# A change to a kernel

A Trainium2 kernel in Tile. Each change is traced through the code before it is run; then its result is given, and at the end why.

## The inputs

From the reference program:

~~~python
D_MODEL = 1024
BATCH = 1
SEQ = 512
DEPTH = 1
CONV_DIM = 512
CONV_WIDTH = 3
N_HEADS = 16
N_KV_HEADS = 4
HEAD_DIM = 64
GROUP = N_HEADS // N_KV_HEADS
CMP_LEN = 32
CMP_STRIDE = 16
CMP_HIDDEN = 256
SEL_LEN = 64
SEL_TOP = 16
WINDOW = 512
Q_BLOCK = 64
N_NSA_BRANCHES = 3
D_FF = -(-8 * D_MODEL // (3 * 256)) * 256
EPS = 1e-6
Q_COLS = N_HEADS * HEAD_DIM
KV_COLS = N_KV_HEADS * HEAD_DIM
IN_SIZES = (CONV_DIM, CONV_DIM, CONV_DIM, Q_COLS,
            KV_COLS, KV_COLS, KV_COLS, KV_COLS, KV_COLS, KV_COLS,
            N_NSA_BRANCHES * N_HEADS, D_MODEL, D_MODEL)
IN_COLS = sum(IN_SIZES)
kernel_name = "hybrid_shortconv_nsa_gated_merge"
_drawn_inputs = setup_inputs
def setup_inputs(seed: int = 0) -> dict:
    key = jax.random.key(seed)
    ks = jax.random.split(key, 20)
    L = DEPTH
    nrm = lambda k, shape, fan_in: jax.random.normal(k, shape, jnp.float32) * (fan_in ** -0.5)
    gain = lambda k, shape: 1.0 + 0.05 * jax.random.normal(k, shape, jnp.float32)
    return {
        "x": jax.random.normal(ks[0], (BATCH, SEQ, D_MODEL), jnp.float32),
        "w_in": nrm(ks[1], (L, D_MODEL, IN_COLS), D_MODEL),
        "conv_w": nrm(ks[2], (L, CONV_WIDTH, CONV_DIM), CONV_WIDTH),
        "w_conv_out": nrm(ks[3], (L, CONV_DIM, D_MODEL), CONV_DIM),
        "cmp_pos_k": 0.1 * jax.random.normal(ks[4], (L, CMP_LEN, HEAD_DIM), jnp.float32),
        "cmp_w1_k": nrm(ks[5], (L, CMP_LEN * HEAD_DIM, CMP_HIDDEN), CMP_LEN * HEAD_DIM),
        "cmp_w2_k": nrm(ks[6], (L, CMP_HIDDEN, HEAD_DIM), CMP_HIDDEN),
        "cmp_pos_v": 0.1 * jax.random.normal(ks[7], (L, CMP_LEN, HEAD_DIM), jnp.float32),
        "cmp_w1_v": nrm(ks[8], (L, CMP_LEN * HEAD_DIM, CMP_HIDDEN), CMP_LEN * HEAD_DIM),
        "cmp_w2_v": nrm(ks[9], (L, CMP_HIDDEN, HEAD_DIM), CMP_HIDDEN),
        "w_attn_out": nrm(ks[10], (L, Q_COLS, D_MODEL), Q_COLS),
        "w_o": nrm(ks[11], (L, D_MODEL, D_MODEL), D_MODEL),
        "g_mix": gain(ks[12], (L, D_MODEL)),
        "g_ffn": gain(ks[13], (L, D_MODEL)),
        "w_gate": nrm(ks[14], (L, D_MODEL, D_FF), D_MODEL),
        "w_up": nrm(ks[15], (L, D_MODEL, D_FF), D_MODEL),
        "w_down": nrm(ks[16], (L, D_FF, D_MODEL), D_FF),
        "g_final": gain(ks[17], (D_MODEL,)),
    }
def setup_inputs(seed=0):
    import zlib
    import numpy as np
    out = dict(_drawn_inputs(seed))
    spreads = {}
    factors = {'cmp_pos_k': 32.685, 'cmp_pos_v': 3.527}
    for name, (base, spread) in spreads.items():
        noise = np.random.default_rng([zlib.crc32(name.encode()), seed]).standard_normal(out[name].shape)
        drawn = base * np.exp(spread * noise) if base else spread * noise
        out[name] = __import__('jax').numpy.asarray(drawn.astype(out[name].dtype))
    for name, factor in factors.items():
        out[name] = (out[name] * factor).astype(out[name].dtype)
    return out
~~~

## The kernel

This version passes the check below. Lines that stand in the diff are not repeated here, as marked.

~~~python
from contextlib import ExitStack
import concourse.bass as bass
import concourse.tile as tile
from concourse import mybir
from concourse.masks import make_identity
F32 = mybir.dt.float32
F32R = mybir.dt.float32r
AF = mybir.ActivationFunctionType
ALU = mybir.AluOpType
PSUM = bass.MemoryType.PSUM
P = 128
S = 512
D = 1024
KD = D // P
NT = S // P
HD = 64
HEADS = 16
KVH = 4
NB = 32
L2 = 16
FT = 22
EPS = 1e-6
NEG = -1.0e30
GELU_C = 0.7978845608028654
GELU_A = 0.044715
def f(ap):
    return ap.bitcast(F32)
def body(tc, a):
    nc = tc.nc
    es = ExitStack()
    def pool(stack, **kw):
        return stack.enter_context(tc.tile_pool(**kw))
    base = pool(es, name="base", bufs=1, side="left")
    wp = pool(es, name="wp", bufs=3, side="left")
    def const(shape, name):
        return base.tile(shape, F32, name=name)
    gmix = const([P, KD], "gmix")
    convw = const([P, 4, 3], "convw")
    posd = [const([P, 2, L2], "posk"), const([P, 2, L2], "posv")]
    ident = const([P, P], "ident")
    tri = const([P, NT, P], "tri")
    cmsk = const([P, NT, NB], "cmsk")
# ... lines 43 to 61 stand in the diff
    def wchunk(src, n, eng=None):
        return split(load(src, n), n, eng)
    def mm3(ps, wh, wl, xh, xl, first, last):
        nc.tensor.matmul(ps, wh, xh, start=first, stop=False)
        nc.tensor.matmul(ps, wh, xl, start=False, stop=False)
        nc.tensor.matmul(ps, wl, xh, start=False, stop=last)
    def denseA(ps, w, xh, xl, nk=KD, off=0, cols=slice(0, S)):
        wh, wl = w
        for k in range(nk):
            c = slice(off + k * P, off + (k + 1) * P)
            mm3(ps, wh[:, c], wl[:, c], xh[:, k, cols], xl[:, k, cols],
                k == 0, k == nk - 1)
# ... lines 74 to 128 stand in the diff
    nc.gpsimd.memset(cmsk, 0.0)
    nc.gpsimd.affine_select(out=cmsk, in_=cmsk, pattern=[[P, NT], [-16, NB]],
                            compare_op=ALU.is_ge, fill=NEG, base=-31, channel_multiplier=1)
    blkH = [None, None]
    blkL = [None, None]
    def build_blocks(v):
        blk = ep.tile([P, L2, KVH, NB], F32, name="blk")
        nc.gpsimd.memset(blk[:, :, :, NB - 1:NB], 0.0)
        for ct in range(2):
            kc = ep.tile([P, S], F32, name="kc", bufs=2)
            nc.vector.tensor_tensor(kc, pc[2 * v + ct], rstdb, op=ALU.mult)
            for hp in range(2):
                rows = slice(hp * HD, (hp + 1) * HD)
                for lp in range(2):
                    s0 = kc[rows, lp:lp + 1]
                    src = bass.AP(tensor=s0.tensor, offset=s0.offset,
                                  ap=[s0.ap[0], [2, L2], [16, NB - 1]])
                    pos = posd[v][rows, lp, :].unsqueeze(2).to_broadcast([HD, L2, NB - 1])
                    nc.vector.tensor_tensor(
                        blk[lp * HD:(lp + 1) * HD, :, 2 * ct + hp, 0:NB - 1],
                        src, pos, op=ALU.add)
        bh = ep.tile([P, L2, KVH * NB], F32R, name="bh")
        bl = ep.tile([P, L2, KVH * NB], F32R, name="bl")
        bv = blk.rearrange("p l h n -> p l (h n)")
        nc.scalar.activation(bh, bv, AF.Copy)
        nc.vector.tensor_tensor(bl, bv, f(bh), op=ALU.subtract)
        blkH[v], blkL[v] = bh, bl
    hid = [None, None]
    def hidden(v, q):
        if q == 0:
            hid[v] = eps.tile([P, S], F32, name="acc")
        wh, wl = wchunk(a["w1"][v, q], 1024)
        for l in range(4):
            l2 = 4 * q + l
            c = slice(l * 256, (l + 1) * 256)
            o = hid[v][:, 0:256]
            bh, bl = blkH[v][:, l2], blkL[v][:, l2]
            nc.tensor.matmul(o, bh, wh[:, c], start=(l2 == 0), stop=False)
            nc.tensor.matmul(o, bh, wl[:, c], start=False, stop=False)
            nc.tensor.matmul(o, bl, wh[:, c], start=False, stop=(l2 == L2 - 1))
    def gelu_T(v):
        x = hid[v][:, 0:256]
        t = ep.tile([P, 256], F32, name="gt")
        nc.scalar.activation(t, x, AF.Square)
        nc.vector.tensor_scalar(t, t, GELU_A, 1.0, op0=ALU.mult, op1=ALU.add)
        nc.vector.tensor_tensor(t, x, t, op=ALU.mult)
        nc.scalar.activation(t, t, AF.Tanh, scale=GELU_C)
        g = ep.tile([P, 256], F32, name="gg")
        nc.vector.scalar_tensor_tensor(g, in0=t, scalar=1.0, in1=x, op0=ALU.add, op1=ALU.mult)
        ps = eps.tile([P, S], F32, name="acc")
        for c in range(2):
            nc.tensor.transpose(ps[:, c * P:(c + 1) * P], g[:, c * P:(c + 1) * P], ident)
        gh = ep.tile([P, 256], F32R, name="gh")
        gl = ep.tile([P, 256], F32R, name="gl")
        nc.scalar.activation(gh, ps[:, 0:256], AF.Copy)
        nc.vector.tensor_tensor(gl, ps[:, 0:256], f(gh), op=ALU.subtract)
        return gh, gl
    def k_cmp():
        gh, gl = gelu_T(0)
        wh, wl = wchunk(a["w2k"], 256, nc.vector)
        ps = eps.tile([P, S], F32, name="acc")
        o = ps[:, 0:P]
        for c in range(2):
# ... lines 192 to 200 stand in the diff
        ps = eps.tile([P, S], F32, name="acc")
        o = ps[:, 0:HD]
        for c in range(2):
            cc = slice(c * P, (c + 1) * P)
            wc_ = slice(c * HD, (c + 1) * HD)
            nc.tensor.matmul(o, gh[:, cc], wh[:, wc_], start=(c == 0), stop=False)
            nc.tensor.matmul(o, gh[:, cc], wl[:, wc_], start=False, stop=False)
            nc.tensor.matmul(o, gl[:, cc], wh[:, wc_], start=False, stop=(c == 1))
        for g in range(KVH):
            src = o[g * NB:(g + 1) * NB]
# ... lines 211 to 239 stand in the diff
                    nc.tensor.matmul(o, nH[:, k, ts_], wh[:, c], start=(k == 0), stop=False)
                    nc.tensor.matmul(o, nH[:, k, ts_], wl[:, c], start=False, stop=False)
# ... lines 242 to 282 stand in the diff
        ps = psA.tile([P, S], F32, name="acc")
        denseA(ps, w, nH, nL)
        q = ap_.tile([P, 2, S], F32R, name="q")
        lo, hi = slice(0, HD), slice(HD, P)
        nc.scalar.activation(q[lo, 0], ps[lo], AF.Copy)
        nc.scalar.activation(q[hi, 1], ps[hi], AF.Copy)
        nc.vector.tensor_tensor(q[hi, 0], ps[lo], f(q[lo, 0]), op=ALU.subtract)
# ... lines 290 to 319 stand in the diff
        qs = slice(i * P, (i + 1) * P)
        w = (i + 1) * P
        ncol = NB + 2 * w
        sm = ap_.tile([P, 2, 3], F32, name="sm")
        fac = ap_.tile([P, 2, 3], F32, name="fac")
        pts = []
        for h in range(2):
            ps = psS.tile([P, 3 * S], F32, name="sc")
            b0 = S - NB - 2 * P
            pieces = [(0, 288)]
            c0 = 288
            while c0 < ncol:
                n = min(512, ncol - c0)
                pieces.append((c0, n))
# ... lines 334 to 341 stand in the diff
            sv = ps[:, S - 2 * P:S - 2 * P + 2 * w].rearrange("p (j b c) -> p b j c", b=2, c=P)
            regs = [(0, NB), (NB, w), (NB + S, w)]
            nc.vector.tensor_tensor_reduce(
                out=pt[:, 0:NB], in0=ps[:, b0:b0 + NB], in1=cmsk[:, i], scale=1.0,
                scalar=-3.0e38, op0=ALU.add, op1=ALU.max, accum_out=mx[:, 0:1])
            for b in range(2):
                r0 = regs[b + 1][0]
                nc.vector.tensor_tensor_reduce(
# ... lines 350 to 359 stand in the diff
        nc.vector.reciprocal(fac, fac)
        gv = gates[:, i].rearrange("p (b h) -> p h b", h=HEADS)[:, 2 * pr:2 * pr + 2]
        nc.vector.tensor_tensor(fac, fac, gv, op=ALU.mult)
        for h in range(2):
            for b in range(3):
                r0, n = regs[b]
                nc.vector.tensor_scalar(pts[h][:, r0:r0 + n], pts[h][:, r0:r0 + n],
                                        fac[:, h, b:b + 1], None, op0=ALU.mult)
        av = psV.tile([P, 2 * P], F32, name="av")
# ... lines 369 to 376 stand in the diff
        nc.tensor.matmul(av, VC[:, g], th[0:NB, 0:256], start=True, stop=False)
        nc.tensor.matmul(av, VC[:, g], tl[0:NB, 0:256], start=False, stop=False)
        for j in range(i + 1):
            tp = psT.tile([P, S], F32, name="tp")
            for b in range(2):
                for h in range(2):
# ... lines 383 to 390 stand in the diff
                bs = slice(b * 256, (b + 1) * 256)
                nc.tensor.matmul(av, VT[:, j, b, g], th[:, bs], start=False, stop=False)
                nc.tensor.matmul(av, VT[:, j, b, g], tl[:, bs], start=False,
                                 stop=(j == i and b == 1))
        ol = ap_.tile([HD, 2 * P], F32, name="ol")
        nc.scalar.activation(ol, av[HD:P], AF.Copy)
        for h in range(2):
# ... lines 398 to 421 stand in the diff
    acc = pool(es, name="accp", bufs=8, space=PSUM, reuse_waits="tile")
    p2 = pool(pst, name="p2", bufs=1, side="left")
    mst = ExitStack()
# ... lines 425 to 468 stand in the diff
    def rms(t, nparts):
        nc.vector.tensor_reduce(st[:, t, 0:1], ssq[:, t, 0:nparts], axis=mybir.AxisListType.X,
                                op=ALU.add)
        nc.vector.tensor_scalar(st[:, t, 0:1], st[:, t, 0:1], 1.0 / D, EPS,
                                op0=ALU.mult, op1=ALU.add)
        nc.gpsimd.tensor_tensor(st[:, t, 1:2], st[:, t, 0:1], mhalf[:, 0:1], op=ALU.pow)
    def wo_evac(ps, c, t):
        cs = slice(c * 256, (c + 1) * 256)
        nc.vector.tensor_tensor(h1[:, t, cs], ps, h1[:, t, cs], op=ALU.add)
        jk = lp.tile([P, S], F32, name="jk", bufs=1)
        nc.scalar.activation(jk[:, 0:256], h1[:, t, cs], AF.Square, accum_out=ssq[:, t, c:c + 1])
    def wo_mm(ps, w, kh, t):
        wh, wl = w
        ts_ = slice(t * P, (t + 1) * P)
        for kk in range(4):
            k = 4 * kh + kk
            c = slice(kk * 256, (kk + 1) * 256)
            nc.tensor.matmul(ps, mH[:, k, ts_], wh[:, c], start=(k == 0), stop=False)
            nc.tensor.matmul(ps, mH[:, k, ts_], wl[:, c], start=False, stop=False)
            nc.tensor.matmul(ps, mL[:, k, ts_], wh[:, c], start=False, stop=(k == KD - 1))
    for c in range(4):
        ws = [wchunk(a["wo"][c, kh], 1024) for kh in range(2)]
        pss = [acc.tile([P, S], F32, name="acc") for _ in range(NT)]
        if c < 3:
            for kh in range(2):
                for t in range(NT):
                    wo_mm(pss[t][:, 0:256], ws[kh], kh, t)
            for t in range(NT):
                wo_evac(pss[t][:, 0:256], c, t)
        else:
            for t in range(NT):
                for kh in range(2):
                    wo_mm(pss[t][:, 0:256], ws[kh], kh, t)
                wo_evac(pss[t][:, 0:256], c, t)
    mst.close()
    oyst.close()
    fp = pool(es, name="fp", bufs=1, side="right")
    n2H = nH
    n2L = nL
    for t in range(NT):
        rms(t, 4)
        n2 = fp.tile([P, D], F32, name="n2", bufs=2)
        nc.vector.scalar_tensor_tensor(n2, in0=h1[:, t], scalar=st[:, t, 1:2], in1=gffn,
                                       op0=ALU.mult, op1=ALU.mult)
        for hf in range(2):
            ps = acc.tile([P, S], F32, name="acc")
            for kk in range(4):
                k = 4 * hf + kk
                nc.tensor.transpose(ps[:, kk * P:(kk + 1) * P], n2[:, k * P:(k + 1) * P], ident)
            pv = ps.rearrange("p (k c) -> p k c", c=P)
            ks_, ts_ = slice(4 * hf, 4 * hf + 4), slice(t * P, (t + 1) * P)
            nc.scalar.activation(n2H[:, ks_, ts_], pv, AF.Copy)
            nc.vector.tensor_tensor(n2L[:, ks_, ts_], pv, f(n2H[:, ks_, ts_]), op=ALU.subtract)
    aH = fp.tile([P, FT, S], F32R, name="aH")
    aL = fp.tile([P, FT, S], F32R, name="aL")
    for ft in range(FT):
        wg = wchunk(a["wg"][ft], 1024)
        wu = wchunk(a["wu"][ft], 1024)
        pg = acc.tile([P, S], F32, name="acc")
        pu = acc.tile([P, S], F32, name="acc")
        if ft == 0:
            for hf in range(2):
                cols = slice(hf * 256, (hf + 1) * 256)
                denseA(pg[:, cols], wg, n2H, n2L, cols=cols)
                denseA(pu[:, cols], wu, n2H, n2L, cols=cols)
        else:
            denseA(pg, wg, n2H, n2L)
            denseA(pu, wu, n2H, n2L)
        sg = fp.tile([P, S], F32, name="sg", bufs=2)
        nc.scalar.activation(sg, pg, AF.Silu)
        nc.vector.tensor_tensor(sg, pu, sg, op=ALU.mult)
        nc.scalar.activation(aH[:, ft], sg, AF.Copy)
        nc.vector.tensor_tensor(aL[:, ft], sg, f(aH[:, ft]), op=ALU.subtract)
    for n in range(2):
        cs = slice(n * 512, (n + 1) * 512)
        pss = [acc.tile([P, S], F32, name="acc") for _ in range(NT)]
        def wd_mm(w, fc, t):
            wh, wl = w
            ts_ = slice(t * P, (t + 1) * P)
            for ff in range(2):
                k = 2 * fc + ff
                c = slice(ff * 512, (ff + 1) * 512)
                nc.tensor.matmul(pss[t], aH[:, k, ts_], wh[:, c], start=(k == 0), stop=False)
                nc.tensor.matmul(pss[t], aH[:, k, ts_], wl[:, c], start=False, stop=False)
                nc.tensor.matmul(pss[t], aL[:, k, ts_], wh[:, c], start=False, stop=(k == FT - 1))
        for fc in range(FT // 2):
            w = wchunk(a["wd"][n, fc], 1024)
            for t in range(NT):
                wd_mm(w, fc, t)
        for t in range(NT):
            nc.vector.tensor_tensor(h1[:, t, cs], pss[t], h1[:, t, cs], op=ALU.add)
            jk = lp.tile([P, S], F32, name="jk", bufs=1)
            nc.scalar.activation(jk, h1[:, t, cs], AF.Square, accum_out=ssq[:, t, n:n + 1])
            if n == 1:
                rms(t, 2)
                nc.vector.scalar_tensor_tensor(h1[:, t], in0=h1[:, t], scalar=st[:, t, 1:2],
                                               in1=gfin, op0=ALU.mult, op1=ALU.mult)
                nc.sync.dma_start(a["out_0"][t], h1[:, t])
    es.close()
def layout(inp):
    import numpy as np
    c = np.ascontiguousarray
    w = inp["w_in"][0]
    def colblocks(m):
        k, n = m.shape
        return c(m.reshape(k // P, P, n // P, P).transpose(2, 1, 0, 3))
    x = inp["x"][0]
    o = {}
    o["x"] = c(x.reshape(NT, P, D))
    o["xT"] = c(x.T.reshape(KD, P, S))
    o["g_mix"] = c(inp["g_mix"][0].reshape(KD, P).T)
    o["conv_w"] = c(inp["conv_w"][0].reshape(3, 4, P).transpose(2, 1, 0))
    for n in "kv":
        p = inp["cmp_pos_" + n][0].reshape(L2, 2, HD).transpose(2, 1, 0)
        o["pos_" + n] = c(np.concatenate([p, p], 0))
    o["wc"] = c(w[:, 2560:3072].reshape(KD, P, 512))
# ... lines 585 to 591 stand in the diff
                           colblocks(w[:, 0:512])], 1))
    o["w1"] = c(np.stack([inp["cmp_w1_" + n][0].reshape(4, 4, P, 256).transpose(0, 2, 1, 3)
                          for n in "kv"]))
    k2 = inp["cmp_w2_k"][0].reshape(2, P, HD).transpose(1, 0, 2)
    o["w2k"] = c(np.concatenate([k2, k2], 2))
    o["w2v"] = c(inp["cmp_w2_v"][0].reshape(2, P, HD).transpose(1, 0, 2))
    o["wgc"] = colblocks(w[:, 4144:5168])
    o["wga"] = colblocks(w[:, 5168:6192])
    o["wco"] = c(colblocks(inp["w_conv_out"][0]).reshape(4, 2, P, 4 * P).transpose(0, 2, 1, 3))
    o["wao"] = colblocks(inp["w_attn_out"][0])
    o["wo"] = c(inp["w_o"][0].reshape(2, 4, P, 4, 256).transpose(3, 0, 2, 1, 4))
    o["g_ffn"] = c(inp["g_ffn"][0].reshape(1, D))
    o["g_final"] = c(inp["g_final"].reshape(1, D))
    o["wg"] = colblocks(inp["w_gate"][0])
    o["wu"] = colblocks(inp["w_up"][0])
    o["wd"] = c(inp["w_down"][0].reshape(FT // 2, 2, P, 2, 512).transpose(3, 0, 2, 1, 4))
    flat = {"wk", "wq", "wgc", "wga", "wao", "wg", "wu"}
    for n in flat:
        o[n] = o[n].reshape(o[n].shape[0], P, -1)
    o["wcv"] = o["wcv"].reshape(4, 3, P, 1024)
    o["w1"] = o["w1"].reshape(2, 4, P, 1024)
    o["w2k"] = o["w2k"].reshape(P, 256)
    o["w2v"] = o["w2v"].reshape(P, 128)
    o["wco"] = o["wco"].reshape(4, P, 1024)
    o["wo"] = o["wo"].reshape(4, 2, P, 1024)
    o["wd"] = o["wd"].reshape(2, FT // 2, P, 1024)
    return o
def kernel(**inputs):
    import numpy as np
    import concourse.bacc as bacc
    from concourse.bass_utils import run_bass_kernel_spmd
    arrays = layout({n: np.asarray(v) for n, v in inputs.items()})
    nc = bacc.Bacc("TRN2", target_bir_lowering=False, num_devices=1)
    a = {n: nc.dram_tensor(n, v.shape, mybir.dt.from_np(v.dtype), kind="ExternalInput").ap()
         for n, v in arrays.items()}
    a["out_0"] = nc.dram_tensor("out_0", (NT, P, D), F32, kind="ExternalOutput").ap()
    with tile.TileContext(nc) as tc:
        body(tc, a)
    r = run_bass_kernel_spmd(nc, [arrays], core_ids=[0])
    return r.results[0]["out_0"].reshape(1, S, D)
~~~

## The check

Each version is built for the chip and then run in the instruction-level simulator with its race detector on. The run must end, and the outputs must be finite and agree with the reference within bounds. A version can fail by a data race, a semaphore race, a deadlock, NaN or inf, wrong values, a read of memory that it has not written, or a refusal by the build. The simulator fills memory that was never written with NaN and refuses most reads of bytes that still belong to an earlier tile. Tile gives a tile its slot at its first write; tiles of one tag take their slots in the order in which the code first writes them, while other ready work may be reordered; a deadlock over slots is found when the kernel is built.

## Change 1, to the kernel above

~~~diff
--- before.py
+++ after.py
@@ -43,19 +43,24 @@
     gates = const([P, NT, 48], "gates")
     rstd = const([P, NT], "rstd")
     mhalf = const([P, NT], "mhalf")
-    gffn = const([P, D], "gffn")
-    gfin = const([P, D], "gfin")
+    rs8 = const([P, NT], "rs8")
+    nrs8 = const([P, NT], "nrs8")
+    rs2 = const([P, NT], "rs2")
+    rstdb = const([P, S], "rstdb")
+    warm = const([P, 1], "warm")
     nc.scalar.dma_start(gmix, a["g_mix"])
+    nc.vector.memset(warm, 0.0)
+    nc.scalar.activation(warm, warm, AF.Exp)
     make_identity(nc, ident)
     nc.gpsimd.memset(mhalf, -0.5)
     def load(src, n):
-        raw = wp.tile([P, 1120], F32, name="raw")
+        raw = wp.tile([P, 1024], F32, name="raw", bufs=2)
         nc.sync.dma_start(raw[:, :n], src)
         return raw
     def split(raw, n, eng=None):
         eng = eng or nc.gpsimd
-        h = wp.tile([P, 1120], F32R, name="wh")
-        l = wp.tile([P, 1120], F32R, name="wl")
+        h = wp.tile([P, 1024], F32R, name="wh")
+        l = wp.tile([P, 1024], F32R, name="wl")
         nc.scalar.activation(h[:, :n], raw[:, :n], AF.Copy)
         eng.tensor_tensor(l[:, :n], raw[:, :n], f(h[:, :n]), op=ALU.subtract)
         return h, l
@@ -74,55 +79,47 @@
     ntp = pool(es, name="ntp", bufs=1, side="left")
     nH = ntp.tile([P, KD, S], F32R, name="nH")
     nL = ntp.tile([P, KD, S], F32R, name="nL")
+    kvst = ExitStack()
+    kvp = pool(kvst, name="kvp", bufs=1, side="left")
+    KC = NB + 8 * P
+    KH = [kvp.tile([P, 2, KC], F32R, name=f"KH{i}") for i in range(2)]
+    KL = [kvp.tile([P, 2, KC], F32R, name=f"KL{i}") for i in range(2)]
+    VT = kvp.tile([P, NT, 2, KVH, P], F32R, name="VT")
+    VC = kvp.tile([NB, KVH, P], F32R, name="VC")
     est = ExitStack()
     ep = pool(est, name="ep", bufs=1, side="right")
     eps = pool(est, name="eps", bufs=8, space=PSUM)
-    xT = ep.tile([P, KD, S], F32, name="xT")
-    xgst = ExitStack()
-    xgp = pool(xgst, name="xgp", bufs=1, side="left")
-    xgH = xgp.tile([P, KD, S], F32R, name="xgH")
-    xgL = xgp.tile([P, KD, S], F32R, name="xgL")
+    ss = ep.tile([P, NT], F32, name="ss")
     pc = [eps.tile([P, S], F32, name="acc") for _ in range(4)]
     for k in range(KD):
-        nc.sync.dma_start(xT[:, k], a["xT"][k])
+        xT = ep.tile([P, S], F32, name="xT", bufs=4)
+        nc.sync.dma_start(xT, a["xT"][k])
         raw = load(a["wc"][k], 512)
-        nc.scalar.activation(xgH[:, k], xT[:, k], AF.Copy, scale=gmix[:, k:k + 1])
-        nc.vector.scalar_tensor_tensor(xgL[:, k], in0=xT[:, k], scalar=gmix[:, k:k + 1],
-                                       in1=f(xgH[:, k]), op0=ALU.mult, op1=ALU.subtract)
+        nc.scalar.activation(nH[:, k], xT, AF.Copy, scale=gmix[:, k:k + 1])
+        nc.vector.scalar_tensor_tensor(nL[:, k], in0=xT, scalar=gmix[:, k:k + 1],
+                                       in1=f(nH[:, k]), op0=ALU.mult, op1=ALU.subtract)
         wh, wl = split(raw, 512)
         for m in range(4):
             c = slice(m * P, (m + 1) * P)
-            mm3(pc[m], wh[:, c], wl[:, c], xgH[:, k], xgL[:, k], k == 0, k == KD - 1)
-    xgst.close()
-    kvst = ExitStack()
-    kvp = pool(kvst, name="kvp", bufs=1, side="left", reuse_waits="tile")
-    KC = NB + 8 * P
-    KH = kvp.tile([P, KVH, KC], F32R, name="KH")
-    KL = kvp.tile([P, KVH, KC], F32R, name="KL")
-    VT = kvp.tile([P, NT, 2, KVH, P], F32R, name="VT")
-    VC = kvp.tile([NB, KVH, P], F32R, name="VC")
+            mm3(pc[m], wh[:, c], wl[:, c], nH[:, k], nL[:, k], k == 0, k == KD - 1)
+        if k % 2 == 1:
+            t = k // 2
+            xt = ep.tile([P, D], F32, name="xt", bufs=2)
+            nc.sync.dma_start(xt, a["x"][t])
+            nc.scalar.activation(xt, xt, AF.Square, accum_out=ss[:, t:t + 1])
     nc.scalar.dma_start(posd[0], a["pos_k"])
     nc.scalar.dma_start(posd[1], a["pos_v"])
     nc.scalar.dma_start(convw, a["conv_w"])
-    ss = ep.tile([P, NT], F32, name="ss")
-    for t in range(NT):
-        xt = ep.tile([P, D], F32, name="xt", bufs=2)
-        nc.sync.dma_start(xt, a["x"][t])
-        nc.scalar.activation(xt, xt, AF.Square, accum_out=ss[:, t:t + 1])
     nc.vector.tensor_scalar(rstd, ss, 1.0 / D, EPS, op0=ALU.mult, op1=ALU.add)
     nc.gpsimd.tensor_tensor(rstd, rstd, mhalf, op=ALU.pow)
+    nc.vector.tensor_scalar_mul(rs8, rstd, 0.125)
+    nc.vector.tensor_scalar_mul(nrs8, rstd, -0.125)
+    nc.vector.tensor_scalar_mul(rs2, rstd, 0.5)
     rps = eps.tile([P, S], F32, name="acc")
     for t in range(NT):
         nc.tensor.transpose(rps[:, t * P:(t + 1) * P],
                             rstd[:, t:t + 1].to_broadcast([P, P]), ident)
-    rstdb = ep.tile([P, S], F32, name="rstdb")
     nc.vector.tensor_copy(rstdb, rps)
-    for k in range(KD):
-        nt_ = ep.tile([P, S], F32, name="nt_", bufs=2)
-        nc.vector.scalar_tensor_tensor(nt_, in0=xT[:, k], scalar=gmix[:, k:k + 1],
-                                       in1=rstdb, op0=ALU.mult, op1=ALU.mult)
-        nc.scalar.activation(nH[:, k], nt_, AF.Copy)
-        nc.vector.tensor_tensor(nL[:, k], nt_, f(nH[:, k]), op=ALU.subtract)
     nc.gpsimd.memset(tri, 0.0)
     nc.gpsimd.affine_select(out=tri[:, NT - 1], in_=tri[:, NT - 1], pattern=[[-1, P]],
                             compare_op=ALU.is_ge, fill=NEG, base=0, channel_multiplier=1)
@@ -192,9 +189,12 @@
             cc = slice(c * P, (c + 1) * P)
             mm3(o, wh[:, cc], wl[:, cc], gh[:, cc], gl[:, cc], c == 0, c == 1)
         ov = o.rearrange("p (g n) -> p g n", n=NB)
-        nc.scalar.activation(KH[:, :, 0:NB], ov, AF.Copy, scale=0.5)
-        nc.vector.scalar_tensor_tensor(KL[:, :, 0:NB], in0=ov, scalar=0.5,
-                                       in1=f(KH[:, :, 0:NB]), op0=ALU.mult, op1=ALU.subtract)
+        for ct in range(2):
+            oc = ov[:, 2 * ct:2 * ct + 2]
+            nc.scalar.activation(KH[ct][:, :, 0:NB], oc, AF.Copy, scale=0.5)
+            nc.vector.scalar_tensor_tensor(KL[ct][:, :, 0:NB], in0=oc, scalar=0.5,
+                                           in1=f(KH[ct][:, :, 0:NB]), op0=ALU.mult,
+                                           op1=ALU.subtract)
     def v_cmp():
         gh, gl = gelu_T(1)
         wh, wl = wchunk(a["w2v"], 128, nc.vector)
@@ -211,29 +211,29 @@
             nc.scalar.activation(VC[:, g, 0:HD], src, AF.Copy, scale=0.5)
             nc.vector.scalar_tensor_tensor(VC[:, g, HD:P], in0=src, scalar=0.5,
                                            in1=f(VC[:, g, 0:HD]), op0=ALU.mult, op1=ALU.subtract)
-    def k_proj(br, ct):
+    def k_proj(br, ct, pp, sp):
         w = wchunk(a["wk"][2 * br + ct], 1024)
-        ps = eps.tile([P, S], F32, name="acc")
+        ps = pp.tile([P, S], F32, name="acc")
         denseA(ps, w, nH, nL)
+        kf = sp.tile([P, S], F32, name="z", bufs=1)
+        nc.vector.tensor_tensor(kf, ps, rstdb, op=ALU.mult)
         for hp in range(2):
-            g = 2 * ct + hp
             me = slice(hp * HD, (hp + 1) * HD)
             ot = slice((1 - hp) * HD, (2 - hp) * HD)
             def dst(t, rows):
-                return t[rows, g, NB:KC].rearrange("p (j b c) -> p b j c", b=2, c=P)[:, br]
-            src = ps[me].rearrange("p (j c) -> p j c", c=P)
+                return t[ct][rows, hp, NB:KC].rearrange("p (j b c) -> p b j c", b=2, c=P)[:, br]
+            src = kf[me].rearrange("p (j c) -> p j c", c=P)
             nc.scalar.activation(dst(KH, me), src, AF.Copy)
             nc.scalar.activation(dst(KH, ot), src, AF.Copy)
             nc.vector.tensor_tensor(dst(KL, me), src, f(dst(KH, me)), op=ALU.subtract)
             nc.vector.tensor_copy(dst(KL, ot), f(dst(KL, me)))
     def v_proj(br):
-        ws = [wchunk(a["wv"][br, kh], 1120) for kh in range(2)]
         ps = [eps.tile([P, S], F32, name="acc") for _ in range(NT)]
-        for kh in range(2):
-            wh, wl = ws[kh]
+        for kh in range(4):
+            wh, wl = wchunk(a["wv"][br, kh], 560)
             for t in range(NT):
-                for kk in range(4):
-                    k = 4 * kh + kk
+                for kk in range(2):
+                    k = 2 * kh + kk
                     c = slice(kk * 280, (kk + 1) * 280)
                     ts_ = slice(t * P, (t + 1) * P)
                     o = ps[t][:, 0:280]
@@ -242,41 +242,41 @@
                     nc.tensor.matmul(o, nL[:, k, ts_], wh[:, c], start=False, stop=(k == KD - 1))
         for t in range(NT):
             src = ps[t][:, 0:256].rearrange("p (g d) -> p g d", d=HD)
-            nc.scalar.activation(VT[:, t, br, :, 0:HD], src, AF.Copy)
-            nc.vector.tensor_tensor(VT[:, t, br, :, HD:P], src, f(VT[:, t, br, :, 0:HD]),
-                                    op=ALU.subtract)
-            nc.scalar.activation(gates[:, t, br * 24:(br + 1) * 24], ps[t][:, 256:280], AF.Sigmoid)
+            r = rstd[:, t:t + 1]
+            nc.scalar.activation(VT[:, t, br, :, 0:HD], src, AF.Copy, scale=r)
+            nc.vector.scalar_tensor_tensor(VT[:, t, br, :, HD:P], in0=src, scalar=r,
+                                           in1=f(VT[:, t, br, :, 0:HD]), op0=ALU.mult,
+                                           op1=ALU.subtract)
+            gt = gates[:, t, br * 24:(br + 1) * 24]
+            nc.scalar.activation(gt, ps[t][:, 256:280], AF.Tanh, scale=rs2[:, t:t + 1])
+            nc.vector.tensor_scalar(gt, gt, 1.0, 0.5, op0=ALU.add, op1=ALU.mult)
     build_blocks(0)
-    k_proj(0, 0)
-    hidden(0, 0)
-    k_proj(0, 1)
-    hidden(0, 1)
-    k_proj(1, 0)
-    hidden(0, 2)
-    hidden(0, 3)
+    k_proj(0, 0, eps, ep)
+    k_proj(1, 0, eps, ep)
+    for q in range(4):
+        hidden(0, q)
     build_blocks(1)
-    k_proj(1, 1)
+    v_proj(0)
     k_cmp()
-    v_proj(0)
-    hidden(1, 0)
-    hidden(1, 1)
-    hidden(1, 2)
-    hidden(1, 3)
+    for q in range(4):
+        hidden(1, q)
     v_proj(1)
     v_cmp()
     est.close()
     oyst = ExitStack()
     oyp = pool(oyst, name="oyp", bufs=1, side="right")
     oT = oyp.tile([P, 8, S], F32, name="oT")
-    yT = oyp.tile([P, 4, S], F32, name="yT")
+    yH = oyp.tile([P, 4, S], F32R, name="yH")
+    yL = oyp.tile([P, 4, S], F32R, name="yL")
+    m1 = oyp.tile([P, 8, S], F32, name="m1")
     ast = ExitStack()
     ap_ = pool(ast, name="ap", bufs=2, side="right")
     psS = pool(ast, name="psS", bufs=1, space=PSUM)
     psT = pool(ast, name="psT", bufs=2, space=PSUM)
     psV = pool(ast, name="psV", bufs=1, space=PSUM)
     psA = pool(ast, name="psA", bufs=2, space=PSUM)
-    nc.scalar.dma_start(gffn, a["g_ffn"].to_broadcast([P, D]))
-    nc.scalar.dma_start(gfin, a["g_final"].to_broadcast([P, D]))
+    rs2b = m1[:, 7]
+    nc.vector.tensor_tensor(rs2b, rstdb, rstdb, op=ALU.mult)
     Q = {}
     def q_proj(pr):
         w = wchunk(a["wq"][pr], 1024)
@@ -290,30 +290,45 @@
         nc.vector.tensor_tensor(q[lo, 1], ps[hi], f(q[hi, 1]), op=ALU.subtract)
         Q[pr] = q
     conv = {}
-    def conv_c(m):
-        w = wchunk(a["wcv"][m, 0], 1024)
+    def dense_n(src):
+        w = wchunk(src, 1024)
         ps = psA.tile([P, S], F32, name="acc")
         denseA(ps, w, nH, nL)
-        c = ap_.tile([P, S], F32, name="cc")
-        nc.scalar.activation(c, ps, AF.Copy)
+        return ps
+    def conv_c(m):
+        ps = dense_n(a["wcv"][m, 0])
+        c = ap_.tile([P, S], F32, name="cc", bufs=1)
+        nc.vector.tensor_tensor(c, ps, rs2b, op=ALU.mult)
         conv["c"] = c
     def conv_h(m):
-        w = wchunk(a["wcv"][m, 1], 1024)
-        ps = psA.tile([P, S], F32, name="acc")
-        denseA(ps, w, nH, nL)
+        ps = dense_n(a["wcv"][m, 1])
         u = ap_.tile([P, S + 2], F32, name="uu", bufs=1)
+        cv = conv["c"]
         nc.gpsimd.memset(u[:, 0:2], 0.0)
-        nc.vector.tensor_tensor(u[:, 2:], ps, conv["c"], op=ALU.mult)
-        cv = conv["c"]
+        nc.vector.tensor_tensor(u[:, 2:], ps, cv, op=ALU.mult)
         nc.vector.tensor_scalar(cv, u[:, 0:S], convw[:, m, 0:1], None, op0=ALU.mult)
         for j in (1, 2):
             nc.vector.scalar_tensor_tensor(cv, in0=u[:, j:j + S], scalar=convw[:, m, j:j + 1],
                                            in1=cv, op0=ALU.mult, op1=ALU.add)
+        nc.gpsimd.tensor_tensor(cv, cv, rstdb, op=ALU.mult)
     def conv_b(m):
-        w = wchunk(a["wcv"][m, 2], 1024)
+        ps = dense_n(a["wcv"][m, 2])
+        y = conv["c"]
+        nc.vector.tensor_tensor(y, ps, y, op=ALU.mult)
+        nc.scalar.activation(yH[:, m], y, AF.Copy)
+        nc.gpsimd.tensor_tensor(yL[:, m], y, f(yH[:, m]), op=ALU.subtract)
+    wco = {}
+    def gate_conv(m):
+        ps = dense_n(a["wgc"][m])
+        z = ap_.tile([P, S], F32, name="z", bufs=1)
+        nc.vector.tensor_tensor(z, ps, rstdb, op=ALU.mult)
+        nc.scalar.activation(z, z, AF.Tanh, scale=0.5)
+        if m % 2 == 0:
+            wco[0] = wchunk(a["wco"][m // 2], 1024)
         ps = psA.tile([P, S], F32, name="acc")
-        denseA(ps, w, nH, nL)
-        nc.vector.tensor_tensor(yT[:, m], ps, conv["c"], op=ALU.mult)
+        denseA(ps, wco[0], yH, yL, nk=4, off=(m % 2) * 512)
+        nc.vector.scalar_tensor_tensor(m1[:, m], in0=z, scalar=1.0, in1=ps,
+                                       op0=ALU.add, op1=ALU.mult)
     def unit(pr, i):
         g = pr // 2
         q = Q[pr]
@@ -334,8 +349,10 @@
                 c0 += n
             for c0, n in pieces:
                 o = ps[:, b0 + c0:b0 + c0 + n]
-                nc.tensor.matmul(o, q[:, h, qs], KH[:, g, c0:c0 + n], start=True, stop=False)
-                nc.tensor.matmul(o, q[:, h, qs], KL[:, g, c0:c0 + n], start=False, stop=True)
+                nc.tensor.matmul(o, q[:, h, qs], KH[g // 2][:, g % 2, c0:c0 + n],
+                                 start=True, stop=False)
+                nc.tensor.matmul(o, q[:, h, qs], KL[g // 2][:, g % 2, c0:c0 + n],
+                                 start=False, stop=True)
             pt = ap_.tile([P, KC], F32, name="pt", bufs=3)
             mx = ap_.tile([P, 3], F32, name="mx")
             nm = ap_.tile([P, 3], F32, name="nm")
@@ -350,10 +367,11 @@
                     out=pt[:, r0:r0 + w].rearrange("p (j c) -> p j c", c=P),
                     in0=sv[:, b], in1=tri[:, NT - 1 - i:NT], scale=1.0, scalar=-3.0e38,
                     op0=ALU.add, op1=ALU.max, accum_out=mx[:, b + 1:b + 2])
-            nc.vector.tensor_scalar(nm, mx, -1.0e29, -0.125, op0=ALU.max, op1=ALU.mult)
+            nc.vector.tensor_scalar(nm, mx, -1.0e29, nrs8[:, i:i + 1], op0=ALU.max, op1=ALU.mult)
             for b in range(3):
                 r0, n = regs[b]
-                nc.scalar.activation(pt[:, r0:r0 + n], pt[:, r0:r0 + n], AF.Exp, scale=0.125,
+                nc.scalar.activation(pt[:, r0:r0 + n], pt[:, r0:r0 + n], AF.Exp,
+                                     scale=rs8[:, i:i + 1],
                                      bias=nm[:, b:b + 1], accum_out=sm[:, h, b:b + 1])
             pts.append(pt)
         nc.vector.tensor_scalar_max(fac, sm, 1.0e-30)
@@ -369,8 +387,8 @@
         tp = psT.tile([P, S], F32, name="tp")
         for h in range(2):
             nc.tensor.transpose(tp[0:NB, h * P:(h + 1) * P], pts[h][:, 0:NB], ident)
-        th = ap_.tile([P, S], F32R, name="th", bufs=3)
-        tl = ap_.tile([P, S], F32R, name="tl", bufs=3)
+        th = ap_.tile([P, S], F32R, name="th", bufs=2)
+        tl = ap_.tile([P, S], F32R, name="tl", bufs=2)
         nc.scalar.activation(th[0:NB, 0:256], tp[0:NB, 0:256], AF.Copy)
         nc.vector.tensor_tensor(tl[0:NB, 0:256], tp[0:NB, 0:256], f(th[0:NB, 0:256]),
                                 op=ALU.subtract)
@@ -383,8 +401,8 @@
                     r0 = NB + b * S + j * P
                     nc.tensor.transpose(tp[:, (2 * b + h) * P:(2 * b + h + 1) * P],
                                         pts[h][:, r0:r0 + P], ident)
-            th = ap_.tile([P, S], F32R, name="th", bufs=3)
-            tl = ap_.tile([P, S], F32R, name="tl", bufs=3)
+            th = ap_.tile([P, S], F32R, name="th", bufs=2)
+            tl = ap_.tile([P, S], F32R, name="tl", bufs=2)
             nc.scalar.activation(th, tp, AF.Copy)
             nc.vector.tensor_tensor(tl, tp, f(th), op=ALU.subtract)
             for b in range(2):
@@ -398,24 +416,21 @@
             hs = slice(h * P, (h + 1) * P)
             nc.vector.tensor_tensor(oT[h * HD:(h + 1) * HD, pr, qs], av[0:HD, hs], ol[:, hs],
                                     op=ALU.add)
-    fill = {}
     cv = [(fn, (m,)) for m in range(4) for fn in (conv_c, conv_h, conv_b)]
+    gc = [(gate_conv, (m,)) for m in range(8)]
+    rest = [(k_proj, (0, 1, psA, ap_)), (k_proj, (1, 1, psA, ap_))] + cv + gc
+    nfill = [3, 3, 3, 3, 3, 2, 2, 3]
+    q_proj(0)
     for pr in range(8):
         fl = [(q_proj, (pr + 1,))] if pr < 7 else []
-        fl += cv[:2 if pr < 4 else 1]
-        cv = cv[2 if pr < 4 else 1:]
-        fill[pr] = fl
-    assert not cv
-    q_proj(0)
-    for pr in range(8):
-        fl = list(fill[pr])
+        fl += rest[:nfill[pr]]
+        rest = rest[nfill[pr]:]
         for i in range(NT):
             unit(pr, i)
             if fl:
                 fn, args = fl.pop(0)
                 fn(*args)
-        for fn, args in fl:
-            fn(*args)
+    assert not rest and not fl
     ast.close()
     kvst.close()
     pst = ExitStack()
@@ -425,44 +440,35 @@
     mp = pool(mst, name="mp", bufs=1, side="right")
     oH = p2.tile([P, 8, S], F32R, name="oH")
     oL = p2.tile([P, 8, S], F32R, name="oL")
-    yH = p2.tile([P, 4, S], F32R, name="yH")
-    yL = p2.tile([P, 4, S], F32R, name="yL")
     mH = mp.tile([P, 8, S], F32R, name="mH")
     mL = mp.tile([P, 8, S], F32R, name="mL")
-    for k in range(4):
-        nc.scalar.activation(yH[:, k], yT[:, k], AF.Copy)
-        nc.vector.tensor_tensor(yL[:, k], yT[:, k], f(yH[:, k]), op=ALU.subtract)
     for k in range(8):
         nc.scalar.activation(oH[:, k], oT[:, k], AF.Copy)
         nc.vector.tensor_tensor(oL[:, k], oT[:, k], f(oH[:, k]), op=ALU.subtract)
     for m in range(8):
-        w = wchunk(a["wgc"][m], 1024)
-        ps = acc.tile([P, S], F32, name="acc")
-        denseA(ps, w, nH, nL)
-        sc = p2.tile([P, S], F32, name="sc_", bufs=2)
-        nc.scalar.activation(sc, ps, AF.Sigmoid)
-        if m % 2 == 0:
-            wco = wchunk(a["wco"][m // 2], 1024)
-        ps = acc.tile([P, S], F32, name="acc")
-        denseA(ps, wco, yH, yL, nk=4, off=(m % 2) * 512)
-        nc.vector.tensor_tensor(sc, ps, sc, op=ALU.mult)
         w = wchunk(a["wga"][m], 1024)
         ps = acc.tile([P, S], F32, name="acc")
         denseA(ps, w, nH, nL)
-        sa = p2.tile([P, S], F32, name="sa_", bufs=2)
-        nc.scalar.activation(sa, ps, AF.Sigmoid)
+        z = p2.tile([P, S], F32, name="z", bufs=4)
+        nc.vector.tensor_tensor(z, ps, rstdb, op=ALU.mult)
+        nc.scalar.activation(z, z, AF.Tanh, scale=0.5)
         w = wchunk(a["wao"][m], 1024)
         ps = acc.tile([P, S], F32, name="acc")
         denseA(ps, w, oH, oL)
-        nc.vector.tensor_tensor(sa, ps, sa, op=ALU.mult)
-        nc.vector.tensor_tensor(sc, sc, sa, op=ALU.add)
-        nc.scalar.activation(mH[:, m], sc, AF.Copy)
-        nc.vector.tensor_tensor(mL[:, m], sc, f(mH[:, m]), op=ALU.subtract)
+        nc.vector.scalar_tensor_tensor(z, in0=z, scalar=1.0, in1=ps, op0=ALU.add, op1=ALU.mult)
+        nc.vector.tensor_tensor(z, z, m1[:, m], op=ALU.add)
+        nc.scalar.activation(mH[:, m], z, AF.Copy, scale=0.5)
+        nc.vector.scalar_tensor_tensor(mL[:, m], in0=z, scalar=0.5, in1=f(mH[:, m]),
+                                       op0=ALU.mult, op1=ALU.subtract)
     pst.close()
     lp = pool(es, name="lp", bufs=1, side="left")
     h1 = lp.tile([P, NT, D], F32, name="h1")
     ssq = lp.tile([P, NT, 4], F32, name="ssq")
     st = lp.tile([P, NT, 2], F32, name="st")
+    gffn = lp.tile([P, D], F32, name="gffn")
+    gfin = lp.tile([P, D], F32, name="gfin")
+    nc.scalar.dma_start(gffn, a["g_ffn"].to_broadcast([P, D]))
+    nc.scalar.dma_start(gfin, a["g_final"].to_broadcast([P, D]))
     for t in range(NT):
         nc.sync.dma_start(h1[:, t], a["x"][t])
     n2st = ExitStack()
@@ -585,7 +591,7 @@
     o["wk"] = colblocks(np.concatenate([w[:, 3072:3328], w[:, 3584:3840]], 1))
     v = [np.concatenate([w[:, 3328:3584], w[:, 4096:4120]], 1),
          np.concatenate([w[:, 3840:4096], w[:, 4120:4144]], 1)]
-    o["wv"] = c(np.stack([m.reshape(2, 4, P, 280).transpose(0, 2, 1, 3).reshape(2, P, 1120)
+    o["wv"] = c(np.stack([m.reshape(4, 2, P, 280).transpose(0, 2, 1, 3).reshape(4, P, 560)
                           for m in v]))
     o["wq"] = colblocks(w[:, 1536:2560])
     o["wcv"] = c(np.stack([colblocks(w[:, 512:1024]), colblocks(w[:, 1024:1536]),
~~~

### Trace

**1. The hunks, in order.**
- Base tiles: `gffn`, `gfin` leave; `rs8`, `nrs8`, `rs2`, `rstdb`, `warm` enter. `raw` becomes 1024 wide with 2 slots; `wh`/`wl` become 1024 wide.
- `kvp` opens before `ep`. `KH`/`KL` become lists of two `[P, 2, 1056]` tiles. `xT` becomes a 4-slot tile. `nH`/`nL` now hold x·g without rstd.
- `k_cmp`: two `ct` halves.
- `k_proj`: pool arguments and a `z` copy times `rstdb`. `v_proj`: four chunks of 560.
- `v_proj` evacuation scales by rstd; gates use Tanh; the call order is new.
- `oyp` holds `yH`, `yL`, `m1`; `rs2b` lives in `m1[:, 7]`.
- Conv is rescaled; `gate_conv` is new.
- Scores index `KH[g // 2][:, g % 2]`; exp scale is `rs8`; `th`/`tl` drop to 2 slots.
- The fill lists use `nfill`.
- The merge loop uses `m1` and `z`; `gffn`/`gfin` move to `lp`.
- `wv` layout is `(4, P, 560)`.

**2. Is the algebra whole without rstd in `nH`?** `denseA` gives [channel, token], so `rstdb` [P, token] is the right factor.
- K gets `kf = ps * rstdb`.
- V comes out as [token, d] and gets `scale=r` with `r = rstd[:, t:t + 1]`.
- Conv: `c` is scaled by rstd², and multiplying by raw h gives the normalised c·h at each token. This happens before the shifts in `u[:, j:j + S]`. Afterwards `cv` times `rstdb` meets raw b.
- Q stays raw, and in `unit` queries are on the output partitions, so `scale=rs8[:, i:i + 1]` is per query.

The max is multiplied by `nrs8`, giving bias −0.125·rstd·max. A fully masked row gives about −1.25e29·rstd + 1.25e28·rstd, so exp is 0 and finite. The scaling agrees.

**3. Sigmoid by Tanh.** `gt` becomes (tanh(rstd·z/2)+1)·0.5, the sigmoid. In the merge, `m1 = (1+tanh)·ps` and `z = (1+tanh)·ps + m1`, and both `mH` and `mL` take 0.5. The factors balance.

**4. `wv` indices.** `m.reshape(4, 2, P, 280).transpose(0, 2, 1, 3)` places row (2·kh+kk)·128+p at [kh, p, kk]. The kernel uses `k = 2 * kh + kk` and `kk * 280`. kh=0 gives k 0,1; kh=1 gives 2,3; kh=3 gives 6,7, where `stop` falls on k=7. The indices match.

**5. Who writes `KH[1]` before it is read?** `k_cmp` writes columns 0:32 of both tiles; `k_proj(0,0)` and `(1,0)` write the rest of `KH[0]`. `k_proj(0,1)` and `(1,1)` head `rest`. At pr=0, `fl` is q_proj(1), k_proj(0,1), k_proj(1,1), conv_c(0), one after each of four units. The first read of `KH[1]` has g=2, at pr=4. Rows `me` and `ot` are both filled for each hp. No unwritten byte is read.

**6. Fill counts.** `rest` has 2+12+8 = 22 entries; `nfill` sums to 3·5+2+2+3 = 22. The longest list is 1+3 = 4 = NT; pr=7 has 3. Both parts of `assert not rest and not fl` hold.

**7. Can `gate_conv(7)` overwrite `rs2b` early?** It writes `m1[:, 7]`, the same bytes. All four `conv_c` precede every `gate_conv` in `rest`, and both accesses are on one tile, so the write-after-read is tracked. `yH`/`yL` for m 0–3 are likewise all written before `gate_conv(0)`.

**8. Slots of `wh`/`wl` (3).** `wco[0]` lives from an even m to the next. Trip m=0: wgc0, wco0. Then at most one wq chunk, then wgc1. Live at worst: wco0, wq, wgc1, with wq's reads earlier in the code. wgc2 comes after wco0's last matmul in code order. `raw` with 2 slots is freed by the split alone. No cycle arises.

**9. Other single slots.** `cc`: conv_c(m+1) first writes after conv_b(m)'s last read, the GpSimd `yL` subtract. `z`: one writer, then its `m1` or `KH`/`KL` reader, before the next. `th` with 2: each pair feeds its matmuls before the third is written. `bh`/`bl`: `build_blocks(1)` follows all four `hidden(0, q)`.

**10. PSUM.** `eps` has 8 slots. At `hidden(0,0)`, pc2, pc3 and hid0 remain live after the k_proj banks drain. `v_proj(0)` follows `build_blocks(1)`, so hid0+4 = 5 are live; `k_cmp` adds at most two more as v_proj drains. Attention uses 3+2+1+2 = 8 banks. `gate_conv` takes two `psA` slots in turn.

**11. SBUF in the attention phase, in bytes per partition.** Left:
- base: 32+64+128+128+512+2048+512+768+32·2+32·3+2048+32 = 6432
- wp: 8192+12288+12288 = 32768
- ntp: 32768
- kvp: 4·8448+16384+2048 = 52224

Left sum: 124192. Right:
- oyp: 16384+8192+8192+16384 = 49152
- ap: q 8192, sm/fac/mx/nm 256, pt 12672, th/tl 8192, ol 2048, cc 2048, uu 2080, z 2048 = 37536

The total is 124192+86688 = 210880. The Trainium skill's SBUF page gives 224 KiB less 16 KiB of descriptor scratch, about 208 KiB = 212992. The margin is about 2,000 bytes, which closes the sum but narrowly. The FFN phase: 6432+65536+26720 left, 102400 right, 201088.

**12. Operands.** The new GpSimd operations read only `cv`, `rstdb`, `y`, `yH`, all SBUF, so the Trainium skill's ban on GpSimd touching PSUM is kept. `tensor_scalar(nm, mx, -1.0e29, nrs8[...])` mixes an immediate with a [P,1] fp32 pointer; the skill's Vector page allows either as a scalar operand. In `k_proj`, Vector subtracts `src` and `f(dst(KH, me))`, both starting at partition 0 or both at 64, so the quadrants are equal. `warm` is set by memset before Exp.

**13. Pool moves.** Right side closes ep, then ap, mp, oyp in stack order; `m1` is read before `oyst.close()`. `p2` (40960) takes kvp's place after `kvst.close()`. `gffn` and `gfin` are loaded in `lp` before the FFN. `n2H = nH` is rewritten after all gate reads, and that tile stays tracked.

**14. Weighing.** No fault was found. The riskiest new access is the reuse of `m1[:, 7]` as `rs2b`, closed by the order `+ cv + gc`. The remaining doubt is the margin of about 2,000 bytes, which would show as a build refusal. The forecast is a pass.

Verdict before the run: it passes the check (chance of passing: 82 in 100).

### Result

The version passed the check.

## Why change 1 passed

A near version deadlocked:

~~~text
DeadlockException: Deadlock detected!
Tile KH_93 (needed by I-679, InstActivation from kernel.py::194) is waiting for a slot of tag 'KH' (without tag= or offset=, a tile's tag is its name) of pool 'kvp' (bufs=1); all of that tag's slots are held by KH_92.
Tile uu_2195 (needed by I-2196, InstMemset from kernel.py::307) is waiting for a slot of tag 'uu' (without tag= or offset=, a tile's tag is its name) of pool 'ap' (bufs=1); all of that tag's slots are held by uu_1704.
[cut]
~~~

From that version to this one:

~~~diff
--- before.py
+++ after.py
@@ -55,5 +55,5 @@
     nc.gpsimd.memset(mhalf, -0.5)
     def load(src, n):
-        raw = wp.tile([P, 1024], F32, name="raw")
+        raw = wp.tile([P, 1024], F32, name="raw", bufs=2)
         nc.sync.dma_start(raw[:, :n], src)
         return raw
@@ -83,6 +83,6 @@
     kvp = pool(kvst, name="kvp", bufs=1, side="left")
     KC = NB + 8 * P
-    KH = [kvp.tile([P, 2, KC], F32R, name="KH") for _ in range(2)]
-    KL = [kvp.tile([P, 2, KC], F32R, name="KL") for _ in range(2)]
+    KH = [kvp.tile([P, 2, KC], F32R, name=f"KH{i}") for i in range(2)]
+    KL = [kvp.tile([P, 2, KC], F32R, name=f"KL{i}") for i in range(2)]
     VT = kvp.tile([P, NT, 2, KVH, P], F32R, name="VT")
     VC = kvp.tile([NB, KVH, P], F32R, name="VC")
@@ -216,5 +216,5 @@
         ps = pp.tile([P, S], F32, name="acc")
         denseA(ps, w, nH, nL)
-        kf = sp.tile([P, S], F32, name="kf", bufs=1)
+        kf = sp.tile([P, S], F32, name="z", bufs=1)
         nc.vector.tensor_tensor(kf, ps, rstdb, op=ALU.mult)
         for hp in range(2):
@@ -276,5 +276,5 @@
     psV = pool(ast, name="psV", bufs=1, space=PSUM)
     psA = pool(ast, name="psA", bufs=2, space=PSUM)
-    rs2b = oyp.tile([P, S], F32, name="rs2b")
+    rs2b = m1[:, 7]
     nc.vector.tensor_tensor(rs2b, rstdb, rstdb, op=ALU.mult)
     Q = {}
@@ -388,6 +388,6 @@
         for h in range(2):
             nc.tensor.transpose(tp[0:NB, h * P:(h + 1) * P], pts[h][:, 0:NB], ident)
-        th = ap_.tile([P, S], F32R, name="th", bufs=3)
-        tl = ap_.tile([P, S], F32R, name="tl", bufs=3)
+        th = ap_.tile([P, S], F32R, name="th", bufs=2)
+        tl = ap_.tile([P, S], F32R, name="tl", bufs=2)
         nc.scalar.activation(th[0:NB, 0:256], tp[0:NB, 0:256], AF.Copy)
         nc.vector.tensor_tensor(tl[0:NB, 0:256], tp[0:NB, 0:256], f(th[0:NB, 0:256]),
@@ -402,6 +402,6 @@
                     nc.tensor.transpose(tp[:, (2 * b + h) * P:(2 * b + h + 1) * P],
                                         pts[h][:, r0:r0 + P], ident)
-            th = ap_.tile([P, S], F32R, name="th", bufs=3)
-            tl = ap_.tile([P, S], F32R, name="tl", bufs=3)
+            th = ap_.tile([P, S], F32R, name="th", bufs=2)
+            tl = ap_.tile([P, S], F32R, name="tl", bufs=2)
             nc.scalar.activation(th, tp, AF.Copy)
             nc.vector.tensor_tensor(tl, tp, f(th), op=ALU.subtract)
~~~

The change turns one `KH` tile into two. They are live together: `k_cmp` writes columns 0 to 31 of both, `k_proj` fills the rest, and `unit` reads `KH[g // 2]`, so `KH[0]` is needed through pr=3. Pool `kvp` has `bufs=1`, and a tile's tag is its name unless given. The line that keeps this right is `name=f"KH{i}"`, with `name=f"KL{i}"` beside it: two tags, one slot each.

The near version had `name="KH"` for both. Its message says KH_93 waits for the only slot of tag 'KH', held by KH_92. The waiting activation fits the second trip of `for ct in range(2)` in `k_cmp`, the first write of `KH[1]`. KH_92 cannot be released until its readers in `unit` have run, and those come after `v_cmp` and `est.close()`. Likely the unfinished `k_cmp` keeps its `eps` bank, so the attention PSUM pools cannot take over the space; the message is cut and does not show that link. The `uu` line is likely a knock-on.

The deciding rule, one tag sharing `bufs` slots with the name as default tag, is stated by the message.

On a chip. No chip run of this version is shown, and a pass in the simulator leaves that open.

The trace in hindsight. The forecast was right. Steps 2 to 7 carried it: scaling, indices, the writers of `KH[1]` and the fill counts hold on recount. The 22 entries, 124192 and 210880 bytes also recount. Step 9 is false in "`z`: one writer": `gate_conv` writes it twice, by `tensor_tensor` and then the in-place Tanh; the slot order still holds. Step 14 names `m1[:, 7]` as riskiest, but no step tests the tags of `KH` and `KL`, the place where the near version broke; step 11 merely counts four tiles of 8448 bytes. The result settles the margin of about 2,000 bytes, since the build accepted it.

To carry over. When one tile in a `bufs=1` pool is split into several tiles that are live together, check that each has its own name or tag, or that the tiles' own `bufs=` gives enough slots, because otherwise a shared name gives them one slot.
